# A change to a kernel

A Trainium2 kernel in raw Bass. Each change is traced through the code before it is run; then its result is given, and at the end why.

## The inputs

From the reference program:

~~~python
D_MODEL = 1024
BATCH = 1
SEQ = 512
DEPTH = 1
PLE_DIM = 256
D_FF = 2816
MLA_HEADS = 8
MLA_NOPE = 64
MLA_ROPE = 32
MLA_QK = MLA_NOPE + MLA_ROPE
MLA_V = 64
MLA_Q_RANK = 256
MLA_KV_RANK = 128
ROPE_THETA = 10000.0
DIFF_HEADS = 4
DIFF_QK = 64
DIFF_V = 2 * DIFF_QK
MIX_WIDTH = MLA_HEADS * MLA_V + DIFF_HEADS * DIFF_V
IN_SIZES = (MLA_Q_RANK, MLA_KV_RANK, MLA_ROPE,
            DIFF_HEADS * 2 * DIFF_QK, DIFF_HEADS * 2 * DIFF_QK, DIFF_HEADS * DIFF_V)
N_IN = sum(IN_SIZES)
IN_OFFSETS = [int(v) for v in np.cumsum(IN_SIZES)[:-1]]
Q_BLOCK = 128
EPS = 1e-6
CHUNK = 64
N_META = 16
HEAD_DIM = 64
ROPE_DIM = HEAD_DIM // 4
ROPE_THETA_2 = 500000.0
SB_HEADS = 8
DSA_HEADS = 8
KV_LATENT = 128
NOPE_DIM = HEAD_DIM - ROPE_DIM
IDX_HEADS = 8
IDX_DIM = 64
TOPK_MAX = 256
N_GROUPS = 4
EXP_PER_GROUP = 8
N_EXPERTS = N_GROUPS * EXP_PER_GROUP
TOP_E = 2
D_EXPERT = 512
EXPERT_BLOCK = 128
NORM_EPS = 1e-6
SB_W = SB_HEADS * HEAD_DIM
DSA_W = DSA_HEADS * HEAD_DIM
def setup_inputs(seed=0):
    out = dict(first_inputs(seed))
    for name, value in second_inputs(seed + 1).items():
        if name != "x":
            out[name + "_2"] = value
    return out
def setup_inputs(seed=0):
    import zlib
    import numpy as np
    out = dict(_drawn_inputs(seed))
    spreads = {}
    factors = {'g_ffn1': 2.9,
     'g_q_lat': 8.0,
     'g_kv_lat': 4.904,
     'g_mla_q': 8.0,
     'g_mla_k': 7.337,
     'g_diff_q': 3.609,
     'g_diff_k': 3.032,
     'g_diff_sub': 3.057,
     'g_ffn2': 3.96,
     'g_ple_in': 6.951,
     'b_ple_gate': 6.067,
     'g_ple_out': 3.373,
     'norm_mix_g_2': 3.454,
     'b_group_2': 48.168,
     'b_router_2': 41.064,
     'norm_final_g_2': 8.1,
     'norm_ffn_g_2': 8.0}
    for name, (base, spread) in spreads.items():
        noise = np.random.default_rng([zlib.crc32(name.encode()), seed]).standard_normal(out[name].shape)
        drawn = base * np.exp(spread * noise) if base else spread * noise
        out[name] = __import__('jax').numpy.asarray(drawn.astype(out[name].dtype))
    for name, factor in factors.items():
        out[name] = (out[name] * factor).astype(out[name].dtype)
    return out
~~~

## The kernel

This version passes the check below. Parts that the changes do not touch are left out, as marked.

~~~python
from contextlib import ExitStack
import numpy as np
import concourse.bass as bass
from concourse import mybir
from concourse.bass import ds
F32 = mybir.dt.float32
I32 = mybir.dt.int32
U32 = mybir.dt.uint32
ALU = mybir.AluOpType
ACT = mybir.ActivationFunctionType
AX = mybir.AxisListType.X
P = 128
D = 1024
PLE_STAGE = 9
PROJ2_STAGE = 13
KD = D // P
S1 = 512
META = 16
S2 = S1 + META
FF = 2816
FT = FF // P
# ... lines 22 to 34 left out
PAIRS = BASE + SPILL
class Geometry:
    def __init__(self, tokens, cuts):
        self.T, self.cuts, self.n = tokens, cuts, tokens // cuts
    def psum(self, PS, bank, lo=0, hi=P):
# ... lines 40 to 42 left out
    def row(self, ap):
# ... lines 44 to 46 left out
    def matmul(self, nc, PS, bank, lhsT, rhs, start, stop, lo=0, m=P):
        for c in range(self.cuts):
            last = nc.tensor.matmul(PS[lo:lo + m, bank + c, 0:self.n], lhsT,
                                    rhs[:, c * self.n:(c + 1) * self.n], start=start, stop=stop)
        return last
G1 = Geometry(S1, 1)
G2 = Geometry(S2, 2)
class Seen:
    def __init__(self):
        self.n = 0
    def after(self, k=1):
        self.n += k
        return self.n
class Ring:
    def __init__(self):
        self.next, self.loads, self.uses = 0, [0, 0], [0, 0]
# ... lines 63 to 68 left out
    def looped(self, i, k, dmas=1):
        s = self.next ^ k
        return s, i * (16 * dmas) + (self.loads[s] + 16 * dmas), i + (self.uses[s] + 1)
    def loop_over(self, count, dmas=1):
        for s in range(2):
            self.loads[s] += 16 * dmas * count
            self.uses[s] += count
# ... lines 76 to 149 left out
def program(nc, I, out, dbg=None, stop=99):
    ctx = ExitStack()
    with ctx:
        HT0, XN0, WS0, CONST0 = 0, 4224, 8448, 14592
        WORK0, WORDS = 16512, 53200
        M = ctx.enter_context(nc.sbuf_tensor("M", [P, WORDS], F32))
        PS = ctx.enter_context(nc.psum_tensor("PS", [P, 8, 512], F32))
        def at(off, *shape, rows=(0, P), dt=None):
            size = int(np.prod(shape))
            assert off + size <= WORDS, (off, size)
            ap = M[rows[0]:rows[1], off:off + size]
            if dt is not None:
                ap = ap.bitcast(dt)
            if len(shape) == 2:
                return ap.rearrange("p (a b) -> p a b", b=shape[1])
            if len(shape) == 3:
                return ap.rearrange("p (a b c) -> p a b c", b=shape[1], c=shape[2])
            return ap
        hT = at(HT0, KD, S2)
        h1 = hT[:, :, META:S2]
        xnT = at(XN0, KD, S2)
        slots = [at(WS0 + 3072 * s, 3072) for s in range(2)]
        def slot(s, off, *shape):
            return at(WS0 + 3072 * s + off, *shape)
# ... lines 174 to 184 left out
        def sem(name):
            return ctx.enter_context(nc.semaphore(name))
        consts_in = sem("consts_in")
        ones_set = sem("ones_set")
        stage_done = sem("stage_done")
        w_ready = [sem(f"w_ready{s}") for s in range(2)]
        w_used = [sem(f"w_used{s}") for s in range(2)]
        out_done = sem("out_done")
        WORKERS = 4
        stage_no = {}
        def stage(eng, name):
            n = stage_no[name] = stage_no.get(name, 0) + 1
            eng.drain().then_inc(stage_done, 1)
            eng.wait_ge(stage_done, WORKERS * n)
        def wcols(name, lo, n):
            w = I[name]
            return w.rearrange("(a p) n -> p a n", p=P)[:, :, lo:lo + n] if isinstance(lo, int) \
                else w.rearrange("(a p) n -> p a n", p=P)[:, :, ds(lo, n)]
        def bc(ap, n):
            return ap.unsqueeze(len(ap.shape)).to_broadcast(list(ap.shape) + [n])
        def over(ap, a):
            return ap.unsqueeze(1).to_broadcast([ap.shape[0], a, ap.shape[1]])
        def sems(*names):
# ... lines 208 to 215 stand in the diff
            return seen[e].setdefault(id(s), Seen()).n
        def after(e, s, k=1):
            count(e, s)
            return seen[e][id(s)].after(k)
        RSTD0 = WORDS - 2 * S2
        rstd, lnv = at(RSTD0, S2), at(RSTD0 + S2, S2)
        LN_EXP, SILU, SIGMOID, EXP = "natural_log_exp_and_others", "silu_and_others", "sigmoid_and_others", "exp_and_others"
        LN = "natural_log"
        def norm_pe(pe, G):
            for a in range(KD):
                pe.wait_ge(sq_ready, after("pe", sq_ready))
                last = G.matmul(nc, PS, 6, ones, xnT[:, a, 0:G.T], a == 0, a == KD - 1)
            last.then_inc(ss_ready, 1)
        def norm_act(act, G, src):
            for a in range(KD):
                nc.scalar.activation(xnT[:, a, 0:G.T], src[:, a, :], ACT.Square).then_inc(sq_ready, 1)
            nc.scalar.preload_act_table_set(LN)
            act.wait_ge(ss_ready, after("act", ss_ready))
            nc.scalar.activation(G.row(lnv[:, 0:G.T]), G.psum(PS, 6), ACT.Ln, bias=eps_col, scale=1.0 / D)
            act.drain()
            nc.scalar.activation(rstd[:, 0:G.T], lnv[:, 0:G.T], ACT.Exp, scale=-0.5).then_inc(rstd_ready, 1)
        def norm_dve(dve, G, src, gain, dest=None, signal=True):
            dest = xnT if dest is None else dest
            dve.wait_ge(rstd_ready, after("dve", rstd_ready))
            for a in range(KD):
                last = nc.vector.scalar_tensor_tensor(dest[:, a, 0:G.T], src[:, a, :], gain[:, a:a + 1],
                                                      rstd[:, 0:G.T], ALU.mult, ALU.mult)
                if signal:
                    last.then_inc(xn_ready, 1)
        def residual_sp(sp, name, tiles):
            ring = rings["sp"]
            with sp.Fori(0, KD // 2) as i:
                for k in range(2):
                    s, ready, use = ring.looped(i, k)
                    sp.wait_ge(w_used[s], use)
                    sp.dma_start(slot(s, 0, tiles, P), wcols(name, i * 2 * P + k * P, P)).then_inc(w_ready[s], 16)
            ring.loop_over(KD // 2)
        def residual_pe(pe, tiles, rhs, row_ready=None):
            ring, base = rings["pe"], count("pe", acc_free)
            with pe.Fori(0, KD // 2) as i:
                for k in range(2):
                    s, ready, use = ring.looped(i, k)
                    pe.wait_ge(w_ready[s], ready)
                    pe.wait_ge(acc_free, i * 2 + (base + k + 1))
                    for a in range(tiles):
                        if row_ready is not None and k == 0:
                            pe.wait_ge(xn_ready, row_ready + a + 1)
                        last = nc.tensor.matmul(PS[:, 4 + k, :], slot(s, 0, tiles, P)[:, a, :], rhs(a),
                                                start=a == 0, stop=a == tiles - 1)
                    last.then_inc(w_used[s], 1)
            ring.loop_over(KD // 2)
            after("pe", acc_free, KD)
        def residual_dve(dve, scale):
            ring = rings["dve"]
            with dve.Fori(0, KD // 2) as i:
                for k in range(2):
                    s, ready, use = ring.looped(i, k)
                    dve.wait_ge(w_used[s], use + 1)
                    row = h1[:, ds(i * 2 + k, 1), :]
# ... lines 275 to 337 stand in the diff
        def load_pe(pe):
            pe.wait_ge(consts_in, CONSTS_IN)
            pe.wait_ge(ones_set, 1)
            pe.wait_ge(xload, 16)
            for a in range(KD):
                pe.wait_ge(tp_free, after("pe", tp_free))
                for t in range(4):
                    last = nc.tensor.transpose(PS[:, a % 2, t * P:(t + 1) * P], xrow[:, t, a * P:(a + 1) * P], ident)
                last.then_inc(tp_ready, 1)
        def load_dve(dve):
            nc.vector.memset(ones, 1.0)
            nc.vector.memset(eps_col, EPS).then_inc(ones_set, 1)
            for a in range(KD):
                dve.wait_ge(tp_ready, after("dve", tp_ready))
                nc.vector.tensor_copy(h1[:, a, :], PS[:, a % 2, :]).then_inc(tp_free, 1)
        cos1, sin1 = at(WORK0, S1), at(WORK0 + 512, S1)
        QT, KT = at(WORK0 + 1024, 8, S1), at(WORK0 + 5120, 8, S1)
        V1 = at(WORK0 + 9216, 4, S1)
        QD, KDf = at(WORK0 + 11264, 4, S1), at(WORK0 + 13312, 4, S1)
        VD = at(WORK0 + 15360, 4, S1)
        qlat, kvlat, krope = at(WORK0 + 17408, 2, S1), at(WORK0 + 18432, S1), at(WORK0 + 18944, S1)
        SQ, RS = at(WORK0 + 19456, 4, S1), at(WORK0 + 21504, 4, S1)
        T1, T2 = at(WORK0 + 23552, 2, S1), at(WORK0 + 24576, 2, S1)
        dist = at(WORK0 + 32768, 896)
        stat = at(WORK0 + 33664, 64)
        mixT = xnT
        lat_sq, lat_ss, lat_rs, lat_x, lat_rot = sems("lat_sq", "lat_ss", "lat_rs", "lat_x", "lat_rot")
        j_proj, j_sq, j_ss, j_rs, j_x, j_rot, j_out = sems("j_proj", "j_sq", "j_ss", "j_rs", "j_x", "j_rot", "j_out")
        v_ready, v_free = sems("v_ready", "v_free")
        tables_in = sem("tables_in")
        credits += [(j_out, 2), (v_free, 2)]
        LAT = ((0, 0, P, 256), (2, 2, P, 128), (3, 3, 32, 32))
        def lat_pe(pe):
            ring = rings["pe"]
            tiles = count("pe", xn_ready)
            after("pe", xn_ready, KD)
            for c, (cols, parts) in enumerate(((256, ((0, 0, P), (1, P, P))), (160, ((2, 0, P), (3, P, 32))))):
                s, ready, use = ring.chunk()
                pe.wait_ge(w_ready[s], ready)
                w = slot(s, 0, KD, cols)
                for bank, lo, m in parts:
                    for a in range(KD):
                        if bank == 0:
                            pe.wait_ge(xn_ready, tiles + a + 1)
                        last = nc.tensor.matmul(PS[0:m, bank, :], w[:, a, lo:lo + m], xnT[:, a, 0:S1],
                                                start=a == 0, stop=a == KD - 1)
                last.then_inc(w_used[s], 1)
# ... lines 385 to 392 left out
        def lat_act(act):
            ring = rings["act"]
            for tiles in (((0, P), (1, P)), ((2, P), (3, 32))):
                s, ready, use = ring.chunk()
                act.wait_ge(w_used[s], use + 1)
# ... lines 398 to 434 left out
        lam_dot, lam_exp = sems("lam_dot", "lam_exp")
# ... lines 436 to 501 left out
        def v_act(act, dest, n=S1):
# ... lines 503 to 523 left out
        def diff_proj_pe(pe):
            ring = rings["pe"]
            with pe.Fori(0, 4) as i:
                for k in range(2):
                    s, ready, use = ring.looped(i, k)
# ... lines 529 to 538 left out
            for c in range(2):
                s, ready, use = ring.chunk()
# ... lines 541 to 549 left out
        def diff_proj_act(act):
            ring = rings["act"]
            with act.Fori(0, 4) as i:
                for k in range(2):
                    s, ready, use = ring.looped(i, k)
# ... lines 555 to 578 left out
        def proj1_sp(sp):
# ... lines 580 to 585 left out
            for lo, cols in ((0, 256), (256, 160)):
                s, ready, use = ring.chunk()
                sp.wait_ge(w_used[s], use)
                sp.dma_start(slot(s, 0, KD, cols), w_in[:, :, lo:lo + cols]).then_inc(w_ready[s], 16)
            s, ready, use = ring.chunk()
            sp.wait_ge(w_used[s], use)
            sp.dma_start(slot(s, 0, 2, 768), I["w_q_up"].rearrange("(a p) n -> p a n", p=P)).then_inc(w_ready[s], 16)
            s, ready, use = ring.chunk()
            sp.wait_ge(w_used[s], use)
            sp.dma_start(slot(s, 0, D), I["w_kv_up"]).then_inc(w_ready[s], 16)
            with sp.Fori(0, 4) as i:
                for k in range(2):
                    s, ready, use = ring.looped(i, k)
# ... lines 599 to 601 left out
            for c in range(2):
                s, ready, use = ring.chunk()
# ... lines 604 to 622 left out
        def mla_heads_pe(pe):
# ... lines 624 to 639 left out
            def values(n):
# ... lines 641 to 644 left out
                for t in range(4):
                    last = nc.tensor.matmul(PS[:, 6 + j % 2, h * 64:h * 64 + 64], PTM[:, n % 3, t * P:(t + 1) * P],
                                            V1[:, t, h * 64:h * 64 + 64], start=h == 0 and t == 0, stop=t == 3,
                                            skip_group_check=True)
# ... lines 649 to 715 left out
        def diff_heads_pe(pe):
            def scores(n):
# ... lines 718 to 720 left out
                for m in range(2):
                    rows = slice(64 * m, 64 * m + 64)
# ... lines 723 to 735 left out
            def values(n):
# ... lines 737 to 740 left out
                for t in range(4):
                    last = nc.tensor.matmul(PS[:, 6 + j % 2, h * P:(h + 1) * P], PTD[:, n % 3, t * P:(t + 1) * P],
                                            VD[:, t, h * P:(h + 1) * P], start=h == 0 and t == 0, stop=t == 3,
                                            skip_group_check=True)
# ... lines 745 to 1205 left out
        def stick_pe(pe):
# ... lines 1207 to 1257 left out
            def values(u):
# ... lines 1259 to 1262 left out
                for k in range(2):
# ... lines 1264 to 1266 left out
                    if part == 1:
                        nc.tensor.matmul(PS[to, 5, 256:272], VA[0:META, 4, i * P + 64 * k:i * P + 64 * k + 64],
                                         AT4[0:META, k, META * i:META * i + META], start=True, stop=False,
                                         skip_group_check=True)
# ... lines 1271 to 1274 left out
                    last = nc.tensor.matmul(PS[to, bank, col:272 if bank == 5 else 256], v, a, start=False, stop=True,
                                            skip_group_check=True)
                last.then_inc(t_av, 1)
            def scores(c):
# ... lines 1279 to 1282 left out
                for k in range(2):
                    rows = slice(64 * k, 64 * k + 64)
# ... lines 1285 to 1389 left out
        E_UNITS = [(j, h) for j in range(4) for h in range(8)] + [(4, 0), (4, 1)]
        LAST = len(E_UNITS) - 1
# ... lines 1392 to 1421 left out
        def dsa_pe(pe):
            def scores(n):
# ... lines 1424 to 1427 left out
                if j < 4:
                    rows = slice(64 * (h % 2), 64 * (h % 2) + 64)
# ... lines 1430 to 1437 left out
                for m in range(4):
                    rows, to = slice(64 * h, 64 * h + 64), slice(32 * m, 32 * m + 32)
# ... lines 1440 to 1470 left out
            def values(n):
                j, h = E_UNITS[n]
                out, tiles = 6 + j % 2, unit_keys(n)
# ... lines 1474 to 1477 left out
                if j < 4:
                    for t in range(tiles):
                        last = nc.tensor.matmul(PS[:, out, h * 64:h * 64 + 64], pt[:, t * P:(t + 1) * P],
                                                VB[:, t, h * 64:h * 64 + 64], start=h == 0 and t == 0, stop=False,
                                                skip_group_check=True)
                    return
                for t in range(tiles):
                    for m in range(4):
                        v = VB[:, t, m * P + h * 64:m * P + h * 64 + 64]
                        nc.tensor.matmul(PS[32 * m:32 * m + 32, out, h * 64:h * 64 + 64],
                                         pt[:, t * P + 32 * m:t * P + 32 * m + 32], v, start=h == 0 and t == 0, stop=False,
                                         skip_group_check=True)
            def values_meta(j):
                out = 6 + j % 2
                pe.wait_ge(e_copied, SLOT["m", j] + 1)
                if j < 4:
                    nc.tensor.matmul(PS[:, out, :], MT[:, j % 2, 0:P], VBD, start=False, stop=True,
                                     skip_group_check=True).then_inc(e_av, 1)
# ... lines 1496 to 1575 left out
        def gates_sp(sp):
            ring = rings["sp"]
            with sp.Fori(0, 4) as i:
                for k in range(2):
                    s, ready, use = ring.looped(i, k, 4)
# ... lines 1581 to 1587 left out
        def gates_pe(pe):
            ring = rings["pe"]
            with pe.Fori(0, 4) as i:
                for k in range(2):
                    s, ready, use = ring.looped(i, k, 4)
                    pe.wait_ge(w_ready[s], ready)
                    for half, (y, off, up) in enumerate(((YA, 0, 2048), (YB, 1024, 2560))):
# ... lines 1595 to 1602 left out
                        last.then_inc(w_used[s] if half else m_up, 1)
            ring.loop_over(4, 4)
        def gates_act(act):
            nc.scalar.preload_act_table_set(SIGMOID)
            with act.Fori(0, 4) as i:
                for k in range(2):
                    for half in range(2):
                        act.wait_ge(m_gate, i * 4 + (2 * k + half + 1))
                        act.wait_ge(m_t, i * 4 + (2 * k + half + 1))
# ... lines 1612 to 1614 left out
        def gates_dve(dve):
            ring = rings["dve"]
            with dve.Fori(0, 4) as i:
                for k in range(2):
                    s, ready, use = ring.looped(i, k, 4)
                    for half in range(2):
                        dve.wait_ge(m_sig, i * 4 + (2 * k + half + 3))
                        if half:
                            dve.wait_ge(w_used[s], use + 1)
                        else:
                            dve.wait_ge(m_up, i * 2 + (k + 1))
                        nc.vector.tensor_tensor(G2.row(GT[:, 2 * k + half, :]), G2.row(GS[:, 2 * k + half, :]),
                                                G2.psum(PS, 4 * half + 2), ALU.mult).then_inc(m_t, 1)
# ... lines 1628 to 1631 left out
        wo_in, hn_ready, hn_free = sems("wo_in", "hn_ready", "hn_free")
# ... lines 1633 to 1645 left out
        def out_act(act):
            for n, (t, lo, w, half) in enumerate(HN_JOBS):
                act.wait_ge(hn_ready, n + 1)
                nc.scalar.activation(HN[0:w, t, 512 * half:512 * half + 512], PS[0:w, n % 2, :], ACT.Copy).then_inc(hn_free, 1)
        def mix2_sp(sp):
# ... lines 1651 to 1653 left out
            sp.dma_start(WO, I["w_o_2"].rearrange("(a p) n -> p a n", p=P)).then_inc(wo_in, 16)
# ... lines 1655 to 1691 left out
        BH = at(RG0, 2, 5 * P)
        CMP = at(RG0 + 2400, 1280)
        AH = at(RG0 + 3700, 2, 5 * PAIRS)
# ... lines 1695 to 1708 left out
        C10 = {n: small(10) for n in ("rank", "pair", "half", "ob", "q", "in", "out")}
# ... lines 1710 to 1713 left out
        CG = [at(WORK0 + 18592 + 1024 * n, D) for n in range(10)]
        GFIN = at(XN0, D)
        u_dram = nc.dram_tensor("u_rows", (S2 + 1, D), F32, kind="Internal").ap()
        y_dram = nc.dram_tensor("expert_rows", (PAIRS * P, D), F32, kind="Internal").ap()
        rw_in, ss_set, rs5, un_ready, u_stored = sems("rw_in", "ss_set", "rs5", "un_ready", "u_stored")
        ut_ready, ut_out, lg_ready = sems("ut_ready", "ut_out", "lg_ready", )
        ge_in, ge_out, ex_in, ex_out = sems("ge_in", "ge_out", "ex_in", "ex_out")
        e_onehot, e_counted, slots_ready, buf_ready = sems("e_onehot", "e_counted", "slots_ready", "buf_ready")
        w1_in, w3_in, w2_in = ([sem(f"{n}{k}") for k in range(2)] for n in ("w1_in", "w3_in", "w2_in"))
        g_in, y_st = sems("g_in", "y_st")
        x_tp, x_cp, h_one, h_done, h_silu, h_mul, h_tp, h_cp, y_done, y_cp = sems(
            "x_tp", "x_cp", "h_one", "h_done", "h_silu", "h_mul", "h_tp", "h_cp", "y_done", "y_cp")
        comb_in, frs, fout = [sem(f"comb_in{t}") for t in range(5)], sem("frs"), sem("fout")
        gfin_in, rows_stored, y_zeroed = sems("gfin_in", "rows_stored", "y_zeroed")
        hsum = sem("hsum")
        credits += [(ut_out, 2)]
        ZERO = at(WORK0 + 12800, D)
        def zero_rows_pool(pool):
            nc.gpsimd.memset(ZERO, 0.0)
            pool.drain()
            for c in range(2):
                lo = (BASE + 8 * c) * P
                pool.dma_start(y_dram[lo:lo + 8 * P, :].rearrange("(c p) d -> p c d", p=P),
                               ZERO.unsqueeze(1).to_broadcast([P, 8, D])).then_inc(y_zeroed, 16)
            pool.wait_ge(y_zeroed, 16 * 2)
        def route_sp(sp):
            sp.wait_ge(stage_done, WORKERS * (PROJ2_STAGE + 3))
            sp.dma_start(GROW, I["norm_ffn_g_2"].to_broadcast([P, D])).then_inc(rw_in, 16)
            sp.dma_start(RW[:, :, 0:4], wcols("w_group_2", 0, 4)).then_inc(rw_in, 16)
            sp.dma_start(RW[:, :, 4:36], wcols("w_router_2", 0, 32)).then_inc(rw_in, 16)
        def route_act(act):
            act.wait_ge(ss_set, 1)
            act.dma_start(u_dram[S2:S2 + 1, :], CMP[0:1, 0:D]).then_inc(u_stored, 16)
            for t, (lo, w) in enumerate(TOK_TILES):
                nc.scalar.activation(JUNK[0:w], HN[0:w, t, :], ACT.Square, accum_out=C5["ss"][0:w, t:t + 1])
                act.drain()
            nc.scalar.activation(C5["rs"], C5["ss"], ACT.Ln, bias=eps_col, scale=1.0 / D)
            act.drain()
            nc.scalar.activation(C5["rs"], C5["rs"], ACT.Exp, scale=-0.5).then_inc(rs5, 1)
            for t, (lo, w) in enumerate(TOK_TILES):
# ... lines 1754 to 1759 left out
        def route_pe(pe):
            pe.wait_ge(un_ready, 5)
            for a in range(KD):
                pe.wait_ge(ut_out, a + 1)
                for t, (lo, w) in enumerate(TOK_TILES):
# ... lines 1765 to 1769 left out
            for t, (lo, w) in enumerate(TOK_TILES):
# ... lines 1771 to 1777 left out
                    nc.tensor.matmul(PS[:, 0, 32 * t:32 * t + 32], C["before"] if b == t else ones, ES[:, b, :],
                                     start=b == 0, stop=b == t)
# ... lines 1780 to 1789 left out
        def route_dve(dve):
# ... lines 1791 to 1812 left out
            G, EG = LG[:, :, 0:4], LG[:, :, 4:36].rearrange("p t (g e) -> p t g e", g=4)
# ... lines 1814 to 1820 left out
            tt(GE, G, bc(C5["gmax"], 4), ALU.subtract).then_inc(ge_in, 1)
# ... lines 1822 to 1830 left out
            tt(C5["ex"], C5["m2"], C5["m1"], ALU.subtract).then_inc(ex_in, 1)
# ... lines 1832 to 1842 left out
            tt(ES, E12[:, 0], E12[:, 1], ALU.add).then_inc(e_onehot, 1)
# ... lines 1844 to 1879 left out
            for j in range(2):
                B = BH[:, j, :].rearrange("p (t s) -> p t s", t=5)
                A = AH[:, j, :].rearrange("p (t b) -> p t b", t=5)
# ... lines 1883 to 1885 left out
            for j in range(2):
                B = BH[:, j, :].rearrange("p (t s) -> p t s", t=5)
                A = AH[:, j, :].rearrange("p (t b) -> p t b", t=5)
# ... lines 1889 to 1994 left out
        def experts_act(act):
            nc.scalar.preload_act_table_set(SILU)
            pairs = pairs_of(act)
            with act.Fori(0, pairs) as i:
# ... lines 1999 to 2002 left out
                nc.scalar.activation(YO.rearrange("p (c n) -> p c n", c=2), PS[:, 5:7, :], ACT.Copy).then_inc(y_cp, 1)
                act.wait_ge(y_cp, i + 2)
                act.dma_start(y_dram[ds(i * P, P), :], YO).then_inc(y_st, 16)
# ... lines 2006 to 2060 left out
        def moe_sp(sp):
# ... lines 2062 to 2064 left out
            sp.dma_start(GFIN, I["norm_final_g_2"].rearrange("(o n) -> o n", o=1).to_broadcast([P, D])).then_inc(gfin_in, 16)
# ... lines 2066 to 2102 left out
        def _(pe):
            load_pe(pe)
            stage(pe, "pe")
            if stop > 1:
                norm_pe(pe, G1); ffn_pe(pe); stage(pe, "pe")
            if stop > 2: mix1_pe(pe)
            if stop > 3:
                norm_pe(pe, G1); ffn_pe(pe); stage(pe, "pe")
# ... lines 2111 to 2114 left out
        def _(act):
            act.wait_ge(consts_in, CONSTS_IN)
            stage(act, "act")
            if stop > 1:
                norm_act(act, G1, h1); ffn_act(act); stage(act, "act")
            if stop > 2: mix1_act(act)
            if stop > 3:
                norm_act(act, G1, h1); ffn_act(act); stage(act, "act")
            if stop > 4: ple_act(act)
            if stop > 5: mix2_act(act)
            if stop > 6: moe_act(act)
        @block.vector
        def _(dve):
            dve.wait_ge(consts_in, CONSTS_IN)
# ... lines 2129 to 2138 stand in the diff
        @block.sync
        def _(sp):
            for s, n in credits:
                sp.sem_inc(s, n)
            load_sp(sp)
            sp.dma_start(at(CONST0, SHAPE_COLS), I["shape_consts"]).then_inc(consts_in, 16)
            sp.dma_start(hT[:, :, 0:META], I["meta_columns"]).then_inc(consts_in, 16)
            sp.dma_start(at(GAIN0, GAIN_COLS), I["gain_columns"]).then_inc(consts_in, 16)
            if stop > 1: ffn_sp(sp, "w_ffn1_gate", "w_ffn1_up", "w_ffn1_down")
            if stop > 2: mix1_sp(sp)
            if stop > 3: ffn_sp(sp, "w_ffn2_gate", "w_ffn2_up", "w_ffn2_down")
            if stop > 4: ple_sp(sp)
            if stop > 5: mix2_sp(sp)
            if stop > 6: moe_sp(sp)
# ... lines 2153 to 2158 left out
def kernel(**inputs):
# ... lines 2160 to 2163 left out
    I = {n: nc.dram_tensor(n, a.shape, F32, kind="ExternalInput").ap() for n, a in arrays.items()}
    out = nc.dram_tensor("out", (1, S1, D), F32, kind="ExternalOutput").ap()
    program(nc, I, out)
# ... lines 2167 to 2181 left out
~~~

## The check

Each version is built for the chip and then run in the instruction-level simulator with its race detector on. The run must end, and the outputs must be finite and agree with the reference within bounds. A version can fail by a data race, a semaphore race, a deadlock, NaN or inf, wrong values, a read of memory that it has not written, or a refusal by the build. The simulator fills memory that was never written with NaN and refuses most reads of bytes that still belong to an earlier tile.

## Change 1, to the kernel above

~~~diff
--- before.py
+++ after.py
@@ -208,8 +208,8 @@
             return [sem(n) for n in names]
         xload, tp_ready, tp_free = sems("xload", "tp_ready", "tp_free")
         sq_ready, ss_ready, rstd_ready, xn_ready = sems("sq_ready", "ss_ready", "rstd_ready", "xn_ready")
-        gate_ready, sg_ready, ffh_ready, acc_free = sems("gate_ready", "sg_ready", "ffh_ready", "acc_free")
-        credits = [(w_used[0], 1), (w_used[1], 1), (tp_free, 2), (ffh_ready, 2), (acc_free, 2)]
+        acc_free, = sems("acc_free")
+        credits = [(w_used[0], 1), (w_used[1], 1), (tp_free, 2), (acc_free, 2)]
         rings = {e: Ring() for e in ("pe", "act", "dve", "pool", "sp")}
         seen = {e: {} for e in rings}
         def count(e, s):
@@ -275,63 +275,298 @@
                     nc.vector.scalar_tensor_tensor(row, PS[:, 4 + k:5 + k, :], scale, row,
                                                    ALU.mult, ALU.add).then_inc(acc_free, 1)
             ring.loop_over(KD // 2)
+        HALF = S1 // 2
+        PRODUCTS = ("P1g", "P1u", "P2g", "P2u", "P5g", "P6g", "P5u", "P6u", "P7g", "P7u", "P4g", "P3g", "P4u", "P3u")
+        TAKES = ("h11", "U2g", "U2u", "U3g", "C22g", "U3u", "C22u", "C21g", "h22", "C12g", "C21u", "h21", "C12u", "h12")
+        DOWN_PRODUCTS = ("P1", "P6", "P7", "P5", "P2", "P3", "P4")
+        SUM_NO = {"S1": 1, "S3": 2, "S2": 3, "S4": 4}
+        FPAIRS, DPAIRS = FT // 2, KD // 2
+        DOWN_PARTS = ((0, 4), (4, 4), (8, 3))
+        DOWN_CHUNKS = [(j, q) for j in range(DPAIRS) for q in range(len(DOWN_PARTS))]
         ffh = at(WORK0, FT, S1)
-        sg = at(WORK0 + FT * S1, 2, S1)
+        XCOMB = at(WORK0 + 11264, 4, 4, HALF)
+        HCOMB = at(WORK0 + 15360, 4, FPAIRS, HALF)
+        P1C = at(WORK0 + 32768, 2, HALF)
+        U2T, U3T = at(WORK0 + 33280, 2, HALF), at(WORK0 + 33792, 2, HALF)
+        GQ = at(WORK0 + 34304, 4, HALF)
+        DU2, DU3, DU4 = (at(WORK0 + 34304 + HALF * k, HALF) for k in range(3))
+        f_prod, p1_copied, wsum_ready, xsum_ready, f_taken, silu_done = sems(
+            "f_prod", "p1_copied", "wsum_ready", "xsum_ready", "f_taken", "silu_done")
+        d_prod, d_chunk, d_taken = sems("d_prod", "d_chunk", "d_taken")
+        wf_ready = [sem(f"wf_ready{s}") for s in range(3)]
+        MATS = 2 * FPAIRS + len(DOWN_CHUNKS)
+        def raw(m):
+            return at(WS0 + 2048 * (m % 3), 8, 2 * P)
+        def raw_part(m, k, mt):
+            if m < 2 * FPAIRS:
+                return raw(m)[:, 4 * k:4 * k + 4, mt * P:(mt + 1) * P]
+            n = DOWN_PARTS[DOWN_CHUNKS[m - 2 * FPAIRS][1]][1]
+            return raw(m).rearrange("p (c k) n -> p c k n", k=2)[:, 0:n, k, mt * P:(mt + 1) * P]
+        def wsum(m, name):
+            n = 4 if m < 2 * FPAIRS else DOWN_PARTS[DOWN_CHUNKS[m - 2 * FPAIRS][1]][1]
+            return at(WORK0 + 26624 + 2048 * (m % 3) + 512 * (SUM_NO[name] - 1), 4, P)[:, 0:n, :]
+        def loads_of(rnd, m):
+            whole, rest = divmod(MATS, 3)
+            return 16 * (rnd * (whole + (m % 3 < rest)) + m // 3 + 1)
+        class Round:
+            def __init__(self):
+                self.n = 0
+        rounds = {e: Round() for e in ("pe", "act", "dve", "sp")}
+        def f_done(rnd, i, name):
+            return 14 * (rnd * FPAIRS + i) + PRODUCTS.index(name) + 1
+        def f_took(rnd, i, name):
+            return 14 * (rnd * FPAIRS + i) + TAKES.index(name) + 1
+        def d_done(rnd, j, name):
+            return 7 * (rnd * DPAIRS + j) + DOWN_PRODUCTS.index(name) + 1
+        DOWN_BANK = {"P1": 6, "P6": 7, "P7": 0, "P5": 3, "P2": 1, "P3": 2, "P4": 4}
+        DOWN_TAKES = {"P1": 2, "P6": 3, "P7": 4, "P5": 6, "P2": 7, "P3": 8, "P4": 9}
+        def down_bank(name):
+            return PS[:, DOWN_BANK[name], 0:HALF]
         def ffn_sp(sp, gate, up, down):
-            ring = rings["sp"]
-            with sp.Fori(0, FT // 2) as i:
-                for k in range(2):
-                    s, ready, use = ring.looped(i, k, 2)
-                    sp.wait_ge(w_used[s], use)
-                    for half, name in enumerate((gate, up)):
-                        sp.dma_start(slot(s, half * KD * P, KD, P), wcols(name, i * 2 * P + k * P, P)
-                                     ).then_inc(w_ready[s], 16)
-            ring.loop_over(FT // 2, 2)
-            residual_sp(sp, down, FT)
+            ring, rnd = rings["sp"], rounds["sp"].n
+            rounds["sp"].n += 1
+            for s in range(2):
+                sp.wait_ge(w_used[s], ring.uses[s] + 1)
+            for m in range(MATS):
+                old = m - 3
+                if 0 <= old < 2 * FPAIRS:
+                    sp.wait_ge(f_prod, f_done(rnd, old // 2, "P3g" if old % 2 == 0 else "P3u"))
+                elif old >= 2 * FPAIRS:
+                    sp.wait_ge(d_chunk, rnd * len(DOWN_CHUNKS) + old - 2 * FPAIRS + 1)
+                if m < 2 * FPAIRS:
+                    sp.dma_start(raw(m), wcols((gate, up)[m % 2], m // 2 * 2 * P, 2 * P)).then_inc(wf_ready[m % 3], 16)
+                else:
+                    j, q = DOWN_CHUNKS[m - 2 * FPAIRS]
+                    lo, n = DOWN_PARTS[q]
+                    rows = I[down].rearrange("(a p) n -> p a n", p=P)[:, 2 * lo:2 * (lo + n), 2 * P * j:2 * P * (j + 1)]
+                    sp.dma_start(raw(m)[:, 0:2 * n, :], rows).then_inc(wf_ready[m % 3], 16)
+            sp.wait_ge(d_chunk, (rnd + 1) * len(DOWN_CHUNKS))
         def ffn_pe(pe):
-            ring = rings["pe"]
+            rnd = rounds["pe"].n
+            rounds["pe"].n += 1
             tiles = count("pe", xn_ready)
             after("pe", xn_ready, KD)
-            base = count("pe", ffh_ready)
-            with pe.Fori(0, FT // 2) as i:
-                for k in range(2):
-                    s, ready, use = ring.looped(i, k, 2)
-                    pe.wait_ge(w_ready[s], ready)
-                    pe.wait_ge(ffh_ready, i * 2 + (base + k + 1))
-                    for half in range(2):
-                        for a in range(KD):
-                            if half == k == 0:
-                                pe.wait_ge(xn_ready, tiles + a + 1)
-                            last = nc.tensor.matmul(PS[:, 2 * k + half, :], slot(s, half * KD * P, KD, P)[:, a, :],
-                                                    xnT[:, a, 0:S1], start=a == 0, stop=a == KD - 1)
-                        last.then_inc(w_used[s] if half else gate_ready, 1)
-            ring.loop_over(FT // 2, 2)
-            pe.wait_ge(ffh_ready, after("pe", ffh_ready, FT) + 2)
-            residual_pe(pe, FT, lambda a: ffh[:, a, :])
+            B = [[xnT[:, 4 * k:4 * k + 4, HALF * n:HALF * n + HALF] for n in range(2)] for k in range(2)]
+            BANK = {"P1": 0, "P2": 0, "P6": 1, "P7": 1, "P4": 1, "P5": 2, "P3": 2}
+            FIRST = ("P1", "P6", "P5")
+            LAST = ("P2", "P4", "P3")
+            def wait_sum(m, name):
+                pe.wait_ge(wsum_ready, 4 * (rnd * MATS + m) + SUM_NO[name])
+            def product(i, name):
+                p, half = name[:2], "gu".index(name[2])
+                m = 2 * i + half
+                if p == "P1":
+                    pe.wait_ge(wf_ready[m % 3], loads_of(rnd, m))
+                    if i > 0 and half == 0:
+                        pe.wait_ge(silu_done, 4 * (rnd * FPAIRS + i - 1) + 1)
+                    if i > 0 and half == 1:
+                        pe.wait_ge(f_taken, f_took(rnd, i - 1, "h11"))
+                    lhs, rhs = raw_part(m, 0, 0), B[0][0]
+                elif p == "P2":
+                    pe.wait_ge(p1_copied, 2 * (rnd * FPAIRS + i) + half + 1)
+                    lhs, rhs = raw_part(m, 1, 0), B[1][0]
+                elif p == "P5":
+                    wait_sum(m, "S1")
+                    pe.wait_ge(xsum_ready, 4 * rnd + 1)
+                    if i > 0:
+                        pe.wait_ge(f_taken, f_took(rnd, i - 1, "C12" + name[2]))
+                    lhs, rhs = wsum(m, "S1"), XCOMB[:, 0, :, :]
+                elif p == "P6":
+                    wait_sum(m, "S2")
+                    pe.wait_ge(xsum_ready, 4 * rnd + 3)
+                    if i > 0:
+                        pe.wait_ge(f_taken, f_took(rnd, i - 1, "C21" + name[2]))
+                    lhs, rhs = wsum(m, "S2"), XCOMB[:, 1, :, :]
+                elif p == "P7":
+                    pe.wait_ge(f_taken, f_took(rnd, i, "U2" + name[2]))
+                    lhs, rhs = wsum(m, "S3"), XCOMB[:, 2, :, :]
+                elif p == "P4":
+                    pe.wait_ge(xsum_ready, 4 * rnd + 4)
+                    pe.wait_ge(f_taken, f_took(rnd, i, "U3" + name[2]))
+                    lhs, rhs = raw_part(m, 1, 1), XCOMB[:, 3, :, :]
+                else:
+                    wait_sum(m, "S4")
+                    pe.wait_ge(f_taken, f_took(rnd, i, "C22" + name[2]))
+                    lhs, rhs = wsum(m, "S4"), B[1][1]
+                for a in range(4):
+                    if i == 0 and name == "P1g":
+                        pe.wait_ge(xn_ready, tiles + a + 1)
+                    if i == 0 and name == "P2g":
+                        pe.wait_ge(xn_ready, tiles + 4 + a + 1)
+                    last = nc.tensor.matmul(PS[:, 3 * half + BANK[p], 0:HALF], lhs[:, a, :], rhs[:, a, :],
+                                            start=p in FIRST and a == 0, stop=p in LAST and a == 3,
+                                            skip_group_check=True)
+                last.then_inc(f_prod, 1)
+            for i in range(FPAIRS):
+                for name in PRODUCTS:
+                    product(i, name)
+            H = [[[ffh[:, 2 * c + k, HALF * n:HALF * n + HALF] for c in range(FPAIRS)] for n in range(2)] for k in range(2)]
+            for t, (j, q) in enumerate(DOWN_CHUNKS):
+                m = 2 * FPAIRS + t
+                lo, n = DOWN_PARTS[q]
+                pe.wait_ge(wf_ready[m % 3], loads_of(rnd, m))
+                if t == 0:
+                    pe.wait_ge(f_taken, f_took(rnd, FPAIRS - 1, "h11"))
+                    pe.wait_ge(silu_done, 4 * (rnd + 1) * FPAIRS)
+                if t <= 2:
+                    pe.wait_ge(f_taken, f_took(rnd, FPAIRS - 1, "h12"))
+                    pe.wait_ge(hsum_ready, (rnd * FPAIRS + lo + n) * 4)
+                for name in DOWN_PRODUCTS:
+                    lhs, rhs = {
+                        "P1": lambda: (raw_part(m, 0, 0), H[0][0]), "P2": lambda: (raw_part(m, 1, 0), H[1][0]),
+                        "P3": lambda: (wsum(m, "S4"), H[1][1]), "P4": lambda: (raw_part(m, 1, 1), hcomb(3)),
+                        "P5": lambda: (wsum(m, "S1"), hcomb(0)), "P6": lambda: (wsum(m, "S2"), hcomb(1)),
+                        "P7": lambda: (wsum(m, "S3"), hcomb(2))}[name]()
+                    if name in ("P6", "P7", "P5", "P3"):
+                        wait_sum(m, {"P6": "S2", "P7": "S3", "P5": "S1", "P3": "S4"}[name])
+                    if q == 0 and j > 0:
+                        pe.wait_ge(d_taken, 9 * (rnd * DPAIRS + j - 1) + DOWN_TAKES[name])
+                    for c in range(n):
+                        last = nc.tensor.matmul(down_bank(name), lhs[:, c, :], rhs[lo + c], start=q == 0 and c == 0,
+                                                stop=q == len(DOWN_PARTS) - 1 and c == n - 1)
+                    if q == len(DOWN_PARTS) - 1:
+                        last.then_inc(d_prod, 1)
+                pe.drain().then_inc(d_chunk, 1)
+        def hcomb(k):
+            return [HCOMB[:, k, c, :] for c in range(FPAIRS)]
+        hsum_ready = sem("hsum_ready")
         def ffn_act(act):
-            ring = rings["act"]
-            gates, used = count("act", gate_ready), count("act", ffh_ready)
+            rnd = rounds["act"].n
+            rounds["act"].n += 1
             nc.scalar.preload_act_table_set(SILU)
-            with act.Fori(0, FT // 2) as i:
-                for k in range(2):
-                    act.wait_ge(gate_ready, i * 2 + (gates + k + 1))
-                    act.wait_ge(ffh_ready, i * 2 + (used + k + 1))
-                    nc.scalar.activation(sg[:, k, :], PS[:, 2 * k, :], ACT.Silu).then_inc(sg_ready, 1)
-            after("act", gate_ready, FT), after("act", ffh_ready, FT)
-            ring.loop_over(FT // 2, 2)
-            ring.loop_over(KD // 2)
-        def ffn_dve(dve):
-            ring, base = rings["dve"], count("dve", sg_ready)
-            with dve.Fori(0, FT // 2) as i:
-                for k in range(2):
-                    s, ready, use = ring.looped(i, k, 2)
-                    dve.wait_ge(sg_ready, i * 2 + (base + k + 1))
-                    dve.wait_ge(w_used[s], use + 1)
-                    nc.vector.tensor_tensor(ffh[:, ds(i * 2 + k, 1), :], sg[:, k:k + 1, :],
-                                            PS[:, 2 * k + 1:2 * k + 2, :], ALU.mult).then_inc(ffh_ready, 1)
-            after("dve", sg_ready, FT)
-            ring.loop_over(FT // 2, 2)
-            residual_dve(dve, 0.5)
+            for i in range(FPAIRS):
+                for half, name in enumerate(("P1g", "P1u")):
+                    if i > 0:
+                        act.wait_ge(f_taken, f_took(rnd, i - 1, "C21u" if half else "C21g"))
+                    act.wait_ge(f_prod, f_done(rnd, i, name))
+                    nc.scalar.activation(P1C[:, half, :], PS[:, 3 * half, 0:HALF], ACT.Copy).then_inc(p1_copied, 1)
+                act.wait_ge(f_prod, f_done(rnd, i, "P2g"))
+                nc.scalar.activation(GQ[:, 0, :], PS[:, 0, 0:HALF], ACT.Silu).then_inc(silu_done, 1)
+                for k, name in ((1, "C22g"), (2, "C21g"), (3, "C12g")):
+                    act.wait_ge(f_taken, f_took(rnd, i, name))
+                    nc.scalar.activation(GQ[:, k, :], GQ[:, k, :], ACT.Silu).then_inc(silu_done, 1)
+        def weight_sums(dve, rnd, m):
+            dve.wait_ge(wf_ready[m % 3], loads_of(rnd, m))
+            old = m - 3
+            if 0 <= old < 2 * FPAIRS:
+                dve.wait_ge(f_prod, f_done(rnd, old // 2, "P3g" if old % 2 == 0 else "P3u"))
+            elif old >= 2 * FPAIRS:
+                dve.wait_ge(d_chunk, rnd * len(DOWN_CHUNKS) + old - 2 * FPAIRS + 1)
+            A = lambda mt, k: raw_part(m, k, mt)
+            nc.vector.tensor_tensor(wsum(m, "S1"), A(1, 0), A(1, 1), ALU.add).then_inc(wsum_ready, 1)
+            nc.vector.tensor_tensor(wsum(m, "S3"), A(0, 0), A(1, 0), ALU.subtract).then_inc(wsum_ready, 1)
+            dve.drain()
+            nc.vector.tensor_tensor(wsum(m, "S2"), wsum(m, "S1"), A(0, 0), ALU.subtract).then_inc(wsum_ready, 1)
+            dve.drain()
+            nc.vector.tensor_tensor(wsum(m, "S4"), A(0, 1), wsum(m, "S2"), ALU.subtract).then_inc(wsum_ready, 1)
+        def ffn_dve(dve, norm):
+            rnd = rounds["dve"].n
+            rounds["dve"].n += 1
+            for m in range(2):
+                weight_sums(dve, rnd, m)
+            norm()
+            dve.drain()
+            B = [[xnT[:, 4 * k:4 * k + 4, HALF * n:HALF * n + HALF] for n in range(2)] for k in range(2)]
+            nc.vector.tensor_tensor(XCOMB[:, 0, :, :], B[0][1], B[0][0], ALU.subtract).then_inc(xsum_ready, 1)
+            nc.vector.tensor_tensor(XCOMB[:, 2, :, :], B[1][1], B[0][1], ALU.subtract).then_inc(xsum_ready, 1)
+            dve.drain()
+            nc.vector.tensor_tensor(XCOMB[:, 1, :, :], B[1][1], XCOMB[:, 0, :, :], ALU.subtract).then_inc(xsum_ready, 1)
+            dve.drain()
+            nc.vector.tensor_tensor(XCOMB[:, 3, :, :], B[1][0], XCOMB[:, 1, :, :], ALU.subtract).then_inc(xsum_ready, 1)
+            def h(i, mt, n):
+                return ffh[:, 2 * i + mt, HALF * n:HALF * n + HALF]
+            def bank(half, k):
+                return PS[:, 3 * half + k, 0:HALF]
+            def hidden_sums(i):
+                nc.vector.tensor_tensor(HCOMB[:, 0, i, :], h(i, 0, 1), h(i, 0, 0), ALU.subtract).then_inc(hsum_ready, 1)
+                nc.vector.tensor_tensor(HCOMB[:, 2, i, :], h(i, 1, 1), h(i, 0, 1), ALU.subtract).then_inc(hsum_ready, 1)
+                dve.drain()
+                nc.vector.tensor_tensor(HCOMB[:, 1, i, :], h(i, 1, 1), HCOMB[:, 0, i, :], ALU.subtract).then_inc(hsum_ready, 1)
+                dve.drain()
+                nc.vector.tensor_tensor(HCOMB[:, 3, i, :], h(i, 1, 0), HCOMB[:, 1, i, :], ALU.subtract).then_inc(hsum_ready, 1)
+            def pe_done(i, name):
+                dve.wait_ge(f_prod, f_done(rnd, i, name))
+            def silu(i, k):
+                dve.wait_ge(silu_done, 4 * (rnd * FPAIRS + i) + k + 1)
+            def gated(dest, k, other):
+                nc.vector.tensor_tensor(dest, GQ[:, k, :], other, ALU.mult).then_inc(f_taken, 1)
+            def added(dest, a, b):
+                nc.vector.tensor_tensor(dest, a, b, ALU.add).then_inc(f_taken, 1)
+            for i in range(FPAIRS):
+                if i > 0:
+                    dve.drain()
+                    hidden_sums(i - 1)
+                    weight_sums(dve, rnd, 2 * i + 1)
+                silu(i, 0)
+                pe_done(i, "P2u")
+                gated(h(i, 0, 0), 0, bank(1, 0))
+                weight_sums(dve, rnd, 2 * i + 2)
+                for half, c in enumerate("gu"):
+                    dve.wait_ge(p1_copied, 2 * (rnd * FPAIRS + i) + half + 1)
+                    pe_done(i, "P6" + c)
+                    added(U2T[:, half, :], P1C[:, half, :], bank(half, 1))
+                pe_done(i, "P7g")
+                added(U3T[:, 0, :], P1C[:, 0, :], bank(0, 1))
+                dve.drain()
+                added(GQ[:, 1, :], U3T[:, 0, :], bank(0, 2))
+                pe_done(i, "P7u")
+                added(U3T[:, 1, :], P1C[:, 1, :], bank(1, 1))
+                dve.drain()
+                added(h(i, 1, 1), U3T[:, 1, :], bank(1, 2))
+                pe_done(i, "P4g")
+                added(GQ[:, 2, :], P1C[:, 0, :], bank(0, 1))
+                silu(i, 1)
+                dve.drain()
+                gated(h(i, 1, 1), 1, h(i, 1, 1))
+                pe_done(i, "P3g")
+                added(GQ[:, 3, :], U2T[:, 0, :], bank(0, 2))
+                pe_done(i, "P4u")
+                added(h(i, 1, 0), P1C[:, 1, :], bank(1, 1))
+                silu(i, 2)
+                dve.drain()
+                gated(h(i, 1, 0), 2, h(i, 1, 0))
+                pe_done(i, "P3u")
+                added(h(i, 0, 1), U2T[:, 1, :], bank(1, 2))
+                silu(i, 3)
+                dve.drain()
+                gated(h(i, 0, 1), 3, h(i, 0, 1))
+            dve.drain()
+            hidden_sums(FPAIRS - 1)
+            weight_sums(dve, rnd, 2 * FPAIRS + 1)
+            def plus_half(row, term):
+                return nc.vector.scalar_tensor_tensor(row, term, 0.5, row, ALU.mult, ALU.add)
+            for t, (j, q) in enumerate(DOWN_CHUNKS):
+                if t + 2 < len(DOWN_CHUNKS):
+                    weight_sums(dve, rnd, 2 * FPAIRS + t + 2)
+                if q < len(DOWN_PARTS) - 1:
+                    continue
+                row = [[h1[:, 2 * j + mt, HALF * n:HALF * n + HALF] for n in range(2)] for mt in range(2)]
+                def done(name):
+                    dve.wait_ge(d_prod, d_done(rnd, j, name))
+                done("P1")
+                plus_half(row[0][0], down_bank("P1")).then_inc(d_taken, 1)
+                nc.vector.tensor_copy(DU3, down_bank("P1")).then_inc(d_taken, 1)
+                done("P6")
+                dve.drain()
+                nc.vector.tensor_tensor(DU2, DU3, down_bank("P6"), ALU.add).then_inc(d_taken, 1)
+                done("P7")
+                dve.drain()
+                nc.vector.tensor_tensor(DU3, DU2, down_bank("P7"), ALU.add).then_inc(d_taken, 1)
+                done("P5")
+                nc.vector.tensor_tensor(DU4, DU2, down_bank("P5"), ALU.add).then_inc(d_taken, 1)
+                dve.drain()
+                plus_half(row[1][0], DU3)
+                plus_half(row[1][1], DU3)
+                plus_half(row[0][1], DU4)
+                dve.drain()
+                plus_half(row[1][1], down_bank("P5")).then_inc(d_taken, 1)
+                done("P2")
+                plus_half(row[0][0], down_bank("P2")).then_inc(d_taken, 1)
+                done("P3")
+                plus_half(row[0][1], down_bank("P3")).then_inc(d_taken, 1)
+                done("P4")
+                plus_half(row[1][0], down_bank("P4")).then_inc(d_taken, 1)
+                dve.drain()
         xrow = at(WORK0, 4, D)
         def load_sp(sp):
             sp.dma_start(xrow, I["x"][0].rearrange("(t p) d -> p t d", p=P)).then_inc(xload, 16)
@@ -2129,10 +2364,10 @@
             load_dve(dve)
             stage(dve, "dve")
             if stop > 1:
-                norm_dve(dve, G1, h1, g["g_ffn1"]); ffn_dve(dve); stage(dve, "dve")
+                ffn_dve(dve, lambda: norm_dve(dve, G1, h1, g["g_ffn1"])); stage(dve, "dve")
             if stop > 2: mix1_dve(dve)
             if stop > 3:
-                norm_dve(dve, G1, h1, g["g_ffn2"]); ffn_dve(dve); stage(dve, "dve")
+                ffn_dve(dve, lambda: norm_dve(dve, G1, h1, g["g_ffn2"])); stage(dve, "dve")
             if stop > 4: ple_dve(dve)
             if stop > 5: mix2_dve(dve)
             if stop > 6: moe_dve(dve)
~~~

### Trace

1. Hunks in order.
 - Semaphores: `gate_ready, sg_ready, ffh_ready` and the `ffh_ready` credit go; `acc_free` stays.
 - FFN: replaced by an unrolled seven-product (Winograd) scheme. New buffers are `XCOMB, HCOMB, P1C, U2T, U3T, GQ, DU2..4`, three raw slots over WS0 and three `wsum` slots. Gate/up use PSUM banks 0-5; down uses 6,7,0,3,1,2,4. 13 semaphores are new.
 - Vector block: `ffn_dve` takes the norm as a callable and runs `weight_sums` for m=0,1 before it.

2. Space, in words from WORK0. ffh 0-11264, XCOMB to 15360, HCOMB 15360+4·11·256=26624, wsum to 32768, P1C to 33280, U2T to 33792, U3T to 34304, GQ to 35328. Absolute end is 16512+35328=51840, and rstd starts at 53200-1056=52144. Raw slots run 8448+3·2048=14592=CONST0. No overlap within the FFN.

3. Is the algebra right? S1=A21+A22, S3=A11-A21, S2=S1-A11, S4=A12-S2. XCOMB 0..3 are B12-B11, B22-T1, B22-B12, B21-T2. `raw_part(m, 1, 0)` is k=1, mt=0, so A12, paired with `B[1][0]`. Bank 1 gathers P6, P6+P7, P6+P7+P4, and bank 2 gathers P5, P5+P3. Adding P1C gives U2, U3, C21; U3T+P5 gives C22; U2T+P5+P3 gives C12. The negated T4 matches the plus sign on P4. For down, K splits by parity: `raw(m).rearrange("p (c k) n ...")` and `ffh[:, 2 * c + k]` agree, and 4+4+3=11 covers 22 tiles. Algebra holds.

4. Do the counts match emission? DVE takes per trip: h11, U2g, U2u, U3g, C22g, U3u, C22u, C21g, h22, C12g, C21u, h21, C12u, h12. These are 14, in `TAKES` order. Sums are emitted S1,S3,S2,S4 as in `SUM_NO`. Matrices are summed as 0,1; trip 0 adds 2; trip 1 adds 3,4; trip 10 adds 21,22; then 23; then 24..33 for t=0..9. That is `MATS`=34, each once and in order. Loads: 34=3·11+1, so slot 0 gets 12 per round, as `loads_of` computes.

5. Raw and wsum slot reuse. Load m=5 waits for old=2 (trip 1 gate) through `f_done(1,"P3g")`=14+12=26. P3g is the last gate product and itself waited on S4, so DVE's raw reads are also over. Load 24 waits on old=21, P3u of trip 10; load 25 waits `d_chunk` 1. `weight_sums` carries the same waits before overwriting wsum. `d_chunk` is raised on `pe.drain()`, which the Trainium skill's PSUM page accepts as a completion barrier. Two DMAs never share a `wf_ready` in flight, since consuming m-3 needed its landing.

6. PSUM banks in trip i. Could P2g write bank 0 while ACT copies it? P2 waits `p1_copied` at 2i+1. P7 waits U2, P4 waits U3, P3 waits C22. For the next trip, P1g waits `silu_done` 4i+1, P1u waits h11, P6 waits C21 and P5 waits C12. Each writer therefore follows its bank's last reader. DVE's read of bank 2 for C22g is covered by P7g, which follows P5g in PE order, and matmuls complete in program order.

7. Written bits. P1, P6 and P5 set start on a=0 only; each bank holds one group, so no other start clears its bits. The reads come mid-group; the PSUM page permits a synchronised read of a partial sum, and `skip_group_check=True` is given. Down groups have seven separate banks, start on q=0,c=0 and stop at q=2.

8. ACT. P1C is overwritten at trip i only after C21g or C21u of i-1, its last reader. GQ0 was read by h11, earlier still. GQ1..3 are written by DVE, activated in place after `f_taken`, and read after `silu`. Those counts are 4i+k+1, in program order. Silu follows the preload; the Trainium skill's ScalarE page says copy stands in every set.

9. DVE read-after-write. S1 to S2 to S4 are drained; XCOMB and HCOMB chains too. U3T then C22 is drained; in-place `gated` follows a drain; U2T is read after several drains. `hidden_sums(i-1)` starts after `dve.drain()`. Down: DU3, DU2, DU3/DU4, and the row updates have drains between dependents. `plus_half(row[1][1], down_bank("P5"))` follows one, and the P2, P3, P4 updates touch rows written before it.

10. Deadlock for i=0: DVE needs loads 0,1, then norm; PE gets xn tiles 1..4 for P1g, 5..8 for P2g; ACT copies release P2. h11 needs silu 0 and P2u. Sums of m=2 need only load 2, issued freely. U2g then releases P7g, U3g releases P4g, C22g releases P3g. For i=5, `weight_sums(11)` waits load 11 and P3g of trip 4, already met; m=12 needs P3u of trip 4, already met. At the end, sums 22 need P3u of trip 9. No cycle.

11. Down hand-over. At t=0 PE waits h11, all `silu_done`, h12 of the last trip and `hsum_ready` 16; t=1 needs 32, t=2 needs 44. So ffh and HCOMB are written and all six banks are free. Bank 6 was read by the norm's Ln, whose result reached PE through rstd and xn. DVE at t=2 sums m=26, needing `d_chunk` 2; PE is then free to finish chunk 2. Next j: takes are 2,3,4,6,7,8,9 for P1,P6,P7,P5,P2,P3,P4 out of nine increments, matching the code. At t=11 no sum remains, and PE needs nothing further.

12. Entry and exit of rounds. SP waits `w_used` at uses+1 on both ring slots; at round 0 the credits meet it. At the end it waits `d_chunk` 12·(rnd+1) before ring slots are rewritten. PE, ACT, DVE and SP all dropped the same `loop_over` calls, so their rings stay aligned. What the pool ring does is left out.

13. Does the enlarged footprint meet other users? `dist` (WORK0+32768) overlaps P1C, and `ZERO` (WORK0+12800) overlaps XCOMB; the old FFN ended at 12288. When dist is loaded and where `zero_rows_pool` is called are left out. Early sums in round 1 write WORK0+26624 up; DVE comes there after mix1, whose last lines are also left out. These stay open, without a printed line that shows a conflict. The semaphore total, net +10, cannot be formed.

14. Removed waits: `ffh_ready` ordered ACT, DVE and PE over `sg` and banks 0-3, and those uses are gone. No printed line still names the removed semaphores. `scalar_tensor_tensor` and `tensor_tensor` here have at most one PSUM input, legal for VectorE.

15. Weighing: no fault is found on the printed lines. The riskiest new access is P7 accumulating into a bank DVE has just read, closed by `pe.wait_ge(f_taken, f_took(rnd, i, "U2" + name[2]))`. Residual risk is the wider WORK0 footprint against unprinted users, which would be a race. The forecast is a pass.

Verdict before the run: it passes the check (chance of passing: 77 in 100).

### Result

The version failed with a data race.

~~~text
RaceCondition: Single-core race (core 0)
WRITE(M) without proper synchronization with prior op READ(M) that updates y_zeroed to 32, but this WRITE only waited on y_zeroed >= 0. The prior op is SDMA packets on SWDGE queue 0 (qPoolDynamic) engines 0,1,2,3,4,5,6,7,8,9,10,11,12,13,14,15 (#1 on engine 0).
Prior Instruction I-76 :  PL DMACopy out=[dt.float32@expert_rows_set+3145728:[[1024, 128], [131072, 8], [1, 1024]]] in=[dt.float32@M_set+29312:[[53200, 128], [0, 8], [1, 1024]]] queue=qPoolDynamic mode=Copy oob_is_err=True cce_op=AluOpType.bypass single_packet=False ant_dge_precooked=False  update:S[y_zeroed]+=16
Current Instruction I-8719 : DVE TensorTensor out=[dt.float32@M_set+29824:[[53200, 128], [1, 1024]]] in=[dt.float32@M_set+6592:[[53200, 128], [528, 4], [1, 256]], dt.float32@M_set+4480:[[53200, 128], [528, 4], [1, 256]]] op=AluOpType.subtract  update:S[xsum_ready]++1
~~~

## Trying a fix

Step 13 named this overlap and left it open. `ZERO` starts at 16512+12800=29312 and spans 1024 words; `XCOMB[:, 2, :, :]` starts at 16512+11264+2048=29824. I-76 may still be reading 29824-30336 when I-8719 writes it with no wait on `y_zeroed`. `XCOMB[:, 1, :, :]` overlaps too; one wait for 32 covers both.

~~~diff
--- before.py
+++ after.py
@@ -466,4 +466,5 @@
                 weight_sums(dve, rnd, m)
             norm()
+            dve.wait_ge(y_zeroed, 16 * 2)
             dve.drain()
             B = [[xnT[:, 4 * k:4 * k + 4, HALF * n:HALF * n + HALF] for n in range(2)] for k in range(2)]
~~~

Both DMAs out of `ZERO` must land before any `XCOMB` write, and the memset precedes them through Pool's drain. In the second round the wait is already met. The new risk is a deadlock, if the left-out Pool block calls `zero_rows_pool` only in the second FFN stage; the low number I-76 makes an early call likely. Another overlap of the wider footprint, such as `dist` with `P1C`, may also have been hidden. A pass remains more likely. Chance of passing: 70 in 100.

The patched version deadlocked.

~~~text
DeadlockException: Deadlock detected!
simulate(): machine quiescent with 24 timeline(s) still parked — deadlock:
  Core 0: DVE waits for PL, PL waits for ACT, ACT waits for DVE.
  The program has branches, so an instruction said to be still to come may never run.
  Core 0: DVE is stuck at I-7379 (Drain, just before kernel.py:471): y_zeroed (Sem254) is 0 and must be >= 32. PL I-75 (DMACopy, kernel.py:1972) would add 16, but comes 14 instructions after I-56, where PL is stuck; 1 more instruction would add to it.
  Core 0: PL is stuck at I-56 (Drain, just before kernel.py:949): stage_done (Sem102) is 5 and must be >= 8. ACT I-6067 (Drain, just before kernel.py:231) would add 1, but comes 83 instructions after I-5922, where 
~~~

### A second try, on top of the first

The first try's overlap stands, but its patch fell short: the wait also ran in the first FFN round. There `y_zeroed` is 0 at I-7379, while Pool is parked at I-56 on `stage_done` >= 8, which is `WORKERS` * 2, the end of the first FFN stage. The `ZERO` DMA I-75 comes 14 instructions later. DVE must finish its round before ACT and DVE can reach that stage, so Pool, ACT and DVE wait in a circle. The racing write I-8719 is therefore the second round's, since the first round's lies just after I-7379. No stage ordered it after the DMA, so `zero_rows_pool` likely runs beside the second FFN. The repair must wait only when `rnd` is above 0. In the first round the memset and DMAs are still to come, behind that round's closing stage.

~~~diff
--- before.py
+++ after.py
@@ -466,5 +466,6 @@
                 weight_sums(dve, rnd, m)
             norm()
-            dve.wait_ge(y_zeroed, 16 * 2)
+            if rnd > 0:
+                dve.wait_ge(y_zeroed, 16 * 2)
             dve.drain()
             B = [[xnT[:, 4 * k:4 * k + 4, HALF * n:HALF * n + HALF] for n in range(2)] for k in range(2)]
~~~

In the second round both increments must arrive before `XCOMB` is written, and the first round needs none of them. The failing run had I-76 issued before the racing DVE write, so Pool reached it without needing DVE to go further, and the circle is gone. The remaining risk is a later fault so far hidden: left-out users of the region above WORK0+12288, or the expert phase. That risk is moderate, so a pass is likelier. Chance of passing: 82 in 100.

The patched version passed the check.

The run confirms that a wait on `y_zeroed` in the second round removes the race and the deadlock; nothing was run on a chip. It cures: both DMAs finish reading `ZERO` before `XCOMB` is written. It holds back `XCOMB[:, 0, :, :]` too, which shares no word with `ZERO`. The first try's "an early call likely" guessed at left-out lines and was wrong; "likely runs beside the second FFN" remains a reading of the runs.

## Why change 1 failed

The rule is that a compute engine may overwrite a DMA's source only when that write is ordered after the DMA's completion, for example by a wait for the full count of its completion semaphore, its own or through another engine that waited. The Trainium skill's DMA page gives that semaphore as the ordering an author has. Before the change `ffh` and `sg` ended at WORK0+12288, below `ZERO`, and that placement protected the FFN.

The deadlock adds a second rule: a wait may stand only where its increments can arrive without progress by the waiter. In the first round Pool reaches the DMAs only after a stage that DVE itself has still to close.

A chip is exposed too. The Trainium skill's architecture page calls unsynchronised access to the same memory a real hazard. If `XCOMB` is written before a DMA has read those words of `ZERO`, non-zero rows can reach `y_dram` (not run).

The trace in hindsight. Step 13 reached the place and dropped it: "`ZERO` (WORK0+12800) overlaps XCOMB; the old FFN ended at 12288", left open for want of the call site. In the printed code the only wait on `y_zeroed` is `pool.wait_ge(y_zeroed, 16 * 2)`, and nothing in `ffn_dve` names that semaphore. The old end below 12800 also showed that the FFN had not needed such a wait. Step 15 then called a different access the riskiest and forecast a pass. The call's position was not needed to see that the new code added no wait for bytes it newly shared. It was needed to tell whether a stage already ordered the two, and to place the repair: the first try's wait, in both rounds, deadlocked, and the patched version waits in the second round only.

Step 2's "No overlap within the FFN" is also wrong: `DU2, DU3, DU4` start at WORK0+34304, the same words as `GQ`. That reuse is safe, because DVE writes them only in the down phase, after its `silu` waits and `gated` reads of `GQ`, with drains between.

The other suspect in step 13, `dist` against `P1C`, stands unchanged in the patched version.

To carry over. When a phase's scratch grows past its old end, compare the new ranges with every other named range at that base, and for each new overlap require an order against the other user's completion, above all when that user is a DMA still reading its source. Before adding a wait to code that runs in several rounds, check for each round that the increments can arrive without the waiter going further.
